# A change to a kernel

A Trainium2 kernel in raw Bass. Each change is traced through the code before it is run; then its result is given, and at the end why.

## The inputs

From the reference program:

~~~python
D_MODEL = 1024
BATCH = 1
SEQ = 2048
DEPTH = 1
POOL_WINDOWS = (2, 4, 8, 16)
POOL_GROUPS = 4
POOL_GROUP_DIM = D_MODEL // 8
POOL_WIDTH = POOL_GROUPS * POOL_GROUP_DIM
HEAD_DIM = 64
ATT_PATTERNS = ((128, 1), (512, 4), (2048, 16))
HEADS_PER_GROUP = 4
N_ATT_HEADS = HEADS_PER_GROUP * len(ATT_PATTERNS)
ATT_WIDTH = N_ATT_HEADS * HEAD_DIM
ATT_OUT_WIDTH = HEADS_PER_GROUP * HEAD_DIM
ALIBI_MAX_BIAS = 8.0
ATT_BLOCK = 128
IN_WIDTH = POOL_WIDTH + 3 * ATT_WIDTH + 2 * D_MODEL
N_EXPERT_GROUPS = 4
EXPERTS_PER_GROUP = 8
N_EXPERTS = N_EXPERT_GROUPS * EXPERTS_PER_GROUP
EXPERT_TOPK = 2
D_EXPERT = D_MODEL // 2
MOE_BLOCK = 128
RMS_EPS = 1e-6
kernel_name = 'hybrid_pool_dilated_attn_hmoe_block'
_drawn_inputs = setup_inputs
def setup_inputs(seed: int = 0) -> dict:
    key = jax.random.key(seed)
    ks = jax.random.split(key, 24)
    f32 = jnp.float32
    L, D = DEPTH, D_MODEL
    def nrm(k, shape, scale):
        return jax.random.normal(k, shape, f32) * scale
    return {
        'x': nrm(ks[0], (BATCH, SEQ, D), 1.0),
        'c': nrm(ks[1], (BATCH, D), 1.0),
        'w_ada': nrm(ks[2], (L, D, 6 * D), 0.5 * D ** -0.5),
        'b_ada': nrm(ks[3], (L, 6 * D), 0.02),
        'g_pre_mix': 1.0 + nrm(ks[4], (L, D), 0.02),
        'g_post_mix': 1.0 + nrm(ks[5], (L, D), 0.02),
        'g_pre_ffn': 1.0 + nrm(ks[6], (L, D), 0.02),
        'g_post_ffn': 1.0 + nrm(ks[7], (L, D), 0.02),
        'w_in': nrm(ks[8], (L, D, IN_WIDTH), D ** -0.5),
        'w_pool_group': nrm(ks[9], (L, POOL_GROUPS, POOL_GROUP_DIM, POOL_GROUP_DIM), POOL_GROUP_DIM ** -0.5),
        'pool_scale': 1.0 + nrm(ks[10], (L, POOL_WIDTH), 0.02),
        'w_branch_pool': nrm(ks[11], (L, POOL_WIDTH, D), POOL_WIDTH ** -0.5),
        'w_branch_att': nrm(ks[12], (L, ATT_OUT_WIDTH, D), ATT_OUT_WIDTH ** -0.5),
        'w_out': nrm(ks[13], (L, D, D), D ** -0.5),
        'w_group_router': nrm(ks[14], (L, D, N_EXPERT_GROUPS), D ** -0.5),
        'b_group_router': nrm(ks[15], (L, N_EXPERT_GROUPS), 0.01),
        'w_expert_router': nrm(ks[16], (L, D, N_EXPERTS), D ** -0.5),
        'b_expert_router': nrm(ks[17], (L, N_EXPERTS), 0.01),
        'w_exp_gate': nrm(ks[18], (L, N_EXPERTS, D, D_EXPERT), D ** -0.5),
        'w_exp_up': nrm(ks[19], (L, N_EXPERTS, D, D_EXPERT), D ** -0.5),
        'w_exp_down': nrm(ks[20], (L, N_EXPERTS, D_EXPERT, D), D_EXPERT ** -0.5),
    }
def setup_inputs(seed=0):
    import zlib
    import numpy as np
    out = dict(_drawn_inputs(seed))
    spreads = {}
    factors = {'g_post_ffn': 8.0, 'b_group_router': 4.119, 'b_expert_router': 3.374}
    for name, (base, spread) in spreads.items():
        noise = np.random.default_rng([zlib.crc32(name.encode()), seed]).standard_normal(out[name].shape)
        drawn = base * np.exp(spread * noise) if base else spread * noise
        out[name] = jnp.asarray(drawn.astype(out[name].dtype))
    for name, factor in factors.items():
        out[name] = (out[name] * factor).astype(out[name].dtype)
    return out
~~~

## The kernel

This version passes the check below. Parts that the changes do not touch are left out, as marked.

~~~python
from contextlib import ExitStack
import concourse.bass as bass
from concourse import mybir
P = 128
D = 1024
SEQ = 2048
KD = D // P
TILES = SEQ // P
TG = SEQ // 512
POOL_WINDOWS = (2, 4, 8, 16)
POOL_TILES = len(POOL_WINDOWS)
HEADS = 12
# ... lines 13 to 19 left out
DE = 512
KE = DE // P
NB = 64
SUM_TILES = 20
NR = EG + NE
ADA_PAIR, ROW_PAIR, CUT_PAIR, ZERO_PAIR, QK_PAIR = 2, 11, 12, 14, 15
KP_MIX = POOL_TILES + 2
EARLY_K = 5
CUT, CUT_RAW = 512, 4
# ... lines 29 to 35 left out
ds = bass.ds
class Chain:
    def __init__(self, eng, sem):
        self.eng, self.sem, self.at, self.n = eng, sem, 0, 0
    def link(self, ins):
        self.n += 1
        ins.then_inc(self.sem, 1)
        self.eng.wait_ge(self.sem, self.at + self.n)
    def turn(self, at):
        self.at, self.n = at, 0
class Scope:
# ... lines 47 to 49 left out
    def sb(self, name, shape, dt=F32):
        return self.ctx.enter_context(self.nc.sbuf_tensor(f"{self.name}_{name}", shape, dt))
    def ps(self, name, shape, dt=F32):
        return self.ctx.enter_context(self.nc.psum_tensor(f"{self.name}_{name}", shape, dt))
    def sem(self, name):
        self.sems.append(self.nc.alloc_semaphore(f"{self.name}_{name}"))
        return self.sems[-1]
# ... lines 57 to 59 left out
def project(nc, x, c, g_pre_mix, ident, w_in, w_ada, h_hi, h_lo, proj, b_ada, gains, mod_dram, y_sum, w_branch_pool, w_branch_att, w_out,
            branch_cut, out_cut, first_qk):
    COLS, RING, XBUF, G = 2 * D, 3, 8, 2
    GROUPS, QUARTERS, WIDE = TILES // G, 4, G * P
    FIRST_GATE = GATE_TILE // 2
    X_FIRST, HALF = 3, KD // 2
    assert IN_TILES // 2 - FIRST_GATE == KD
    with ExitStack() as ctx:
# ... lines 68 to 86 left out
        summed = [s.sem(f"summed{i}") for i in range(2)]
# ... lines 88 to 93 left out
        ada_rows, ada_cols = s.sb("rows", [3 * KD, P]), s.sb("cols", [P, 3 * KD])
        shift, scale = s.sb("shift", [P, KD]), s.sb("scale", [P, KD])
        eps = s.sb("eps", [P, 1])
        ms, root, rstd = s.sb("ms", [P, TILES]), s.sb("root", [P, TILES]), s.sb("rstd", [P, TILES])
        c_loaded, rows_loaded = s.sem("c_loaded"), s.sem("rows_loaded")
        chunk_loaded = [s.sem(f"chunk_loaded{r}") for r in range(RING)]
# ... lines 100 to 115 left out
        def chunk(k):
            r = k % RING
# ... lines 118 to 121 left out
        def x_landed(eng, t):
            eng.wait_ge(x_loaded[t % XBUF], 16 * (t // XBUF + 1))
# ... lines 124 to 129 left out
        def later_rows(n):
            t, cols = n * CUT // D, ds(n * CUT % D, CUT)
            if t < POOL_TILES:
                return w_branch_pool[0, ds(t * P, P), cols]
            return w_branch_att[0, ds((t - POOL_TILES) * P, P), cols] if t < KP_MIX else w_out[0, ds((t - KP_MIX) * P, P), cols]
        def later_cut(n, part):
            t, cols = n * CUT // D, ds(n * CUT % D, CUT)
            return branch_cut[part, ds(t * P, P), cols] if t < KP_MIX else out_cut[part, ds((t - KP_MIX) * P, P), cols]
# ... lines 138 to 141 left out
        with nc.Block() as block:
            @block.sync
            def _(sp):
# ... lines 145 to 158 left out
                for k in range(KD):
                    if k >= RING:
                        sp.wait_ge(chunk_used, k - RING + 1)
                    sp.dma_start(chunk(k), ada[:, k, 0:COLS]).then_inc(chunk_loaded[k % RING], 16)
# ... lines 163 to 171 left out
                for t in range(4, TILES):
# ... lines 173 to 181 left out
                for j in range(1, PAIRS):
# ... lines 183 to 205 left out
                    if j >= ZERO_PAIR:
                        for n in range(4 * (j - ZERO_PAIR), 4 * (j - ZERO_PAIR) + 4):
                            sp.dma_start(y_sum[ds(n * P, P), :], zero).then_inc(sum_zeroed, 16)
# ... lines 209 to 216 left out
            def _(act):
                def weight_high(j, u):
                    act.wait_ge(loaded[u], 16 * j + 16)
                    act.wait_ge(summed[u], TG * j + TG)
                    nc.scalar.activation(w_hi[:, u, :, :], raw[:, u, :, :], ACT.Copy).then_inc(hi_ready[u], 1)
                def mean_square(t):
# ... lines 223 to 225 left out
                    nc.scalar.activation(sq, x_tile(t), ACT.Square, accum_out=ms[:, t:t + 1]).then_inc(squared, 1)
# ... lines 227 to 269 left out
            def _(pe):
                for u in range(2):
                    pe.sem_inc(summed[u], TG)
# ... lines 273 to 278 left out
                def pair_of_tiles(j):
                    for u in range(2):
                        pe.wait_ge(lo_ready[u], j + 1)
                        for tg in range(TG):
                            pe.wait_ge(taken[u], TG * j + tg + 1)
                            for k in range(KD):
                                mm = three(u, tg, k)
                            mm.then_inc(summed[u], 1)
                def turn(step):
# ... lines 288 to 294 left out
                    for k in range(2):
                        for m in range(G):
                            tr = pe.transpose(turn_bank(step)[:, k, ds(m * P, P)], x_tile(G * g + m)[:, ds((2 * q + k) * P, P)],
                                              ident[:, :])
                    tr.then_inc(turned, 1)
                def first_pair(u, tg, first, last):
                    pe.wait_ge(lo_ready[u], 1)
                    pe.wait_ge(h_lo_ready, 2 * tg + 2)
                    for k in range(KD):
                        mm = three(u, tg, k)
                        for step in range(first + (last - first) * k // KD, first + (last - first) * (k + 1) // KD):
                            turn(step)
                    mm.then_inc(summed[u], 1)
                pe.wait_ge(rows_loaded, 32)
                pe.transpose(bias_cols, ada_rows[:, :], ident[0:3 * KD, 0:3 * KD]).then_inc(cols_turned, 1)
# ... lines 310 to 313 left out
                for half in range(2):
                    for m in range(2):
                        for i in range(HALF):
                            mm = pe.matmul(mod_cols(half, m)[:, i:i + 1], mod_acc[:, ds((KD * m + HALF * half + i) * P, P)], ones[:, :],
                                           start=True, stop=True)
                    mm.then_inc(mod_summed, 1)
# ... lines 320 to 344 left out
            def _(dve):
# ... lines 346 to 368 left out
                def add_chunk(k):
                    dve.wait_ge(chunk_loaded[k % RING], 16 * (k // RING + 1))
# ... lines 371 to 415 left out
                def take(j, u, dilation):
                    view = out[:, u, :].rearrange("p (r m) -> p m r", r=dilation)
                    per = 512 // dilation
                    for tg in range(TG):
                        dve.wait_ge(summed[u], TG * j + TG + tg + 1)
# ... lines 421 to 445 left out
                for j in range(first, PAIRS):
# ... lines 447 to 466 left out
                    if j == ROW_PAIR - 1:
                        dve.wait_ge(bias_loaded, 16)
                        for n in range(8):
                            cols = ds(n * 512, 512)
                            dve.wait_ge(row_summed, n + 1)
                            dve.tensor_tensor(mod_row[:, cols], psum[0:1, 0, n % TG, :], mod_row[:, cols], ALU.add).then_inc(row_added, 1)
                        dve.wait_ge(row_added, 8)
def constants(nc, ident):
    with ExitStack() as ctx:
        s = Scope(nc, ctx, "const")
        zeroed, ready = s.sem("zeroed"), s.sem("ready")
        with nc.Block() as block:
            @block.gpsimd
            def _(pool):
                pool.memset(ident[:, :], 0.0).then_inc(zeroed, 1)
                pool.wait_ge(zeroed, 1)
                pool.affine_select(out=ident[:, :], in_=ident[:, :], compare_op=ALU.not_equal, fill=1.0,
# ... lines 484 to 487 left out
def attend(nc, proj, ident, att, branch_cut, w_pool_group, pool_scale, wb_hi, wb_lo, wg, scale, pooled,
           w_group_router, w_expert_router, b_group_router, b_expert_router, wr, rbias, first_qk):
    units = []
    for g, dilation in enumerate(DILATIONS):
        blocks_of_residue = TILES // dilation
        width = P if blocks_of_residue == 1 else 2 * P
        step = 512 // width
        for pair in range(PAIRS_OF_GROUP):
            for b in range(0, TILES, step):
# ... lines 497 to 504 left out
    with ExitStack() as ctx:
        s = Scope(nc, ctx, "att")
        second_qk, v_raw = s.sb("second_qk", [P, 2, SEQ]), s.sb("v_raw", [P, 2, SEQ])
        v = s.sb("v", [P, 2, TILES, P])
# ... lines 509 to 517 left out
        p_turn = s.ps("p_turn", [P, 2, 512])
# ... lines 519 to 532 left out
        def copy_turn(eng, copy, turn, a, dst):
            eng.wait_ge(turned[a], turn + 1)
            copy(dst, p_turn[:, a, :]).then_inc(copied[a], 1)
        def v_dst(q, half, a):
            return v[:, q % 2, ds(8 * half + 4 * a, 4), :].rearrange("p b f -> p (b f)")
        def copy_v(eng, copy, n, a):
            q = pair_of[n]
            if n in v_half_at:
                if q >= 2:
                    eng.wait_ge(weighed, last_of[q - 2] + 1)
                copy_turn(eng, copy, turn_of[n] - 1, a, v_dst(q, v_half_at[n], a))
        def copy_probs(eng, copy, n, a):
            if n >= 2:
                eng.wait_ge(weighed, n - 1)
            copy_turn(eng, copy, turn_of[n], a, probs_dst(n, a))
        with nc.Block() as block:
            @block.sync
            def _(sp):
# ... lines 551 to 568 left out
                for n, (g, pair, b, step, width) in enumerate(units):
# ... lines 570 to 574 left out
                    per = TILES // dilation
# ... lines 576 to 586 left out
            def _(pool):
# ... lines 588 to 601 left out
                for q in range(6):
# ... lines 603 to 605 left out
                    for a in range(2):
                        head = HPG * g + 2 * pair + a
                        slope = 2.0 ** (-8.0 * (head + 1) / HEADS) * DILATIONS[g]
                        src = dist_own if DILATIONS[g] == TILES else dist
                        w = src.shape[1]
# ... lines 611 to 616 left out
            def _(pe):
                def scores(n):
# ... lines 619 to 624 left out
                    for m in range(step):
                        blk = b + m
                        before = max(blk - 1, 0) if width == 2 * P else blk
                        for a in range(2):
                            part = ds(64 * a, 64)
                            if width == 2 * P and blk == 0:
                                for half in range(2):
                                    mm = pe.matmul(p_score[:, n % 2, a, ds(half * P, P)], qk(q, 0)[part, 0:P],
                                                   qk(q, 1)[part, 0:P], start=True, stop=True)
                                continue
                            mm = pe.matmul(p_score[:, n % 2, a, ds(m * width, width)],
                                           qk(q, 0)[part, ds(blk * P, P)],
                                           qk(q, 1)[part, ds(before * P, width)], start=True, stop=True)
                    mm.then_inc(scored, 1)
                def turn(index, tile):
                    for a in range(2):
                        if index:
                            pe.wait_ge(copied[a], index)
                        for m in range(4):
                            tr = pe.transpose(p_turn[:, a, ds(m * P, P)], tile(a, m), ident[:, :])
# ... lines 645 to 653 left out
                def weigh(n):
# ... lines 655 to 661 left out
                    for a in range(2):
                        for m in range(step):
                            for half in range(halves):
                                blk = max(b + m + half + 1 - halves, 0)
                                mm = pe.matmul(p_out[:, n % 2, ds((m * 2 + a) * 64, 64)],
                                               probT[:, n % 2, a, ds((m * halves + half) * P, P)],
                                               v[:, q % 2, blk, ds(64 * a, 64)], start=(half == 0), stop=(half == halves - 1))
                    mm.then_inc(weighed, 1)
# ... lines 670 to 680 left out
            def _(act):
# ... lines 682 to 693 left out
                copy = lambda d, x: nc.scalar.activation(d, x, ACT.Copy)
                exps(0)
                copy_v(act, copy, 0, 0)
                exps(1)
                for n in range(N):
                    copy_probs(act, copy, n, 0)
                    if n + 1 < N:
                        copy_v(act, copy, n + 1, 0)
# ... lines 702 to 704 left out
            def _(dve):
                def soft(n):
# ... lines 707 to 714 left out
                    first = width == P or b % (TILES // DILATIONS[g]) == 0
# ... lines 716 to 747 left out
def out_tile(pe, bank, z_hi, z_lo, t, wo_hi, wo_lo, late_hi, late_lo, k, cols):
    m_hi, m_lo = merged_tile(z_hi, t)[:, k, :], merged_tile(z_lo, t)[:, k, :]
    w_hi, w_lo = (wo_hi[:, k, cols], wo_lo[:, k, cols]) if k < EARLY_K else (late_hi[:, k - EARLY_K, cols], late_lo[:, k - EARLY_K, cols])
    pe.matmul(bank, m_hi, w_hi, start=(k == 0), stop=False)
    pe.matmul(bank, m_hi, w_lo, start=False, stop=False)
    return pe.matmul(bank, m_lo, w_hi, start=False, stop=(k == KD - 1))
def merge(nc, proj, att, ident, w_hi, w_lo, wg, scale, pooled, z_hi, z_lo, out_cut, wo_hi, wo_lo, merged, y):
# ... lines 755 to 758 left out
    DUOS = TILES // 2
    RP, RA, BANKS = 14, 5, 4
    AHEAD = 2
    with ExitStack() as ctx:
# ... lines 763 to 779 left out
        late_loaded = [s.sem(f"late_loaded{k}") for k in range(EARLY_K, KD)]
# ... lines 781 to 787 left out
        p_turn = lambda n: n if n < KD else 2 * n - KD + 1
# ... lines 789 to 799 left out
        with nc.Block() as block:
# ... lines 801 to 860 left out
            def _(pool):
# ... lines 862 to 865 left out
                pool.wait_ge(y_summed, p_turn(UNITS - 1) + 1)
                for k in range(EARLY_K, KD):
                    for i, w in enumerate((w_hi, w_lo)):
                        pool.dma_start(w[:, k - EARLY_K, :], out_cut[i, ds(k * P, P), :]).then_inc(late_loaded[k - EARLY_K], 16)
            @block.tensor
            def _(pe):
# ... lines 872 to 879 left out
                def turn(p):
# ... lines 881 to 883 left out
                    for k in range(KA):
                        for i in range(2):
                            tr = pe.transpose(y[:, 1, ds((p % 2) * 512 + (2 * k + i) * P, P)], o[:, p % 2, i, ds(k * P, P)], ident[:, :])
                    tr.then_inc(o_turned, 1)
                def branch(n, index, k0, k1, in_hi, in_lo):
                    c, d = divmod(n, KD)
                    if index >= BANKS:
                        pe.wait_ge(y_taken, index - BANKS + 1)
                    cols, bank = ds(d * P, P), y_bank(index)
                    for k in range(k0, k1):
                        x_hi, x_lo = in_hi[:, c % 2, k - k0, :], in_lo[:, c % 2, k - k0, :]
                        pe.matmul(bank, w_hi[:, k, cols], x_hi, start=(k == k0), stop=False)
                        pe.matmul(bank, w_hi[:, k, cols], x_lo, start=False, stop=False)
                        mm = pe.matmul(bank, w_lo[:, k, cols], x_hi, start=False, stop=(k == k1 - 1))
                    mm.then_inc(y_summed, 1)
                mix_pooled(0, range(KP))
                for n, phase, d in steps_of_stage():
# ... lines 901 to 904 left out
                    if phase < CHUNKS:
                        if d == 0:
                            pe.wait_ge(z_lo_ready, KP * (phase + 1))
                        branch(n + KD, p_turn(n + KD), 0, KP, z_hi, z_lo)
# ... lines 909 to 916 left out
                for ks in (range(EARLY_K), range(EARLY_K, KD)):
                    for t in range(AHEAD):
                        for half in range(2):
                            cols = ds(half * 512, 512)
                            for k in ks:
                                if k >= EARLY_K:
                                    pe.wait_ge(late_loaded[k - EARLY_K], 32)
                                out_tile(pe, y[:, t, cols], z_hi, z_lo, t, wo_hi, wo_lo, w_hi, w_lo, k, cols)
# ... lines 925 to 966 left out
            def _(dve):
# ... lines 968 to 1002 left out
                def apply_p(n):
                    gate = gate_p[:, n % RP, :]
                    dve.wait_ge(p_gated, n + 1)
                    dve.wait_ge(y_summed, p_turn(n) + 1)
                    dve.tensor_tensor(gate, y_bank(p_turn(n)), gate, ALU.mult).then_inc(y_taken, 1)
# ... lines 1008 to 1033 left out
LAST = TILES - 1
# ... lines 1035 to 1061 left out
    chain.link(dve.tensor_tensor(c["both"][:, tiles, :], pick[:, 0, tiles, :], pick[:, 1, tiles, :], ALU.add))
    for t in range(first, end):
        chain.link(dve.tensor_tensor(c["prefix"][:, t + 1, :], c["prefix"][:, t, :], c["both"][:, t, :], ALU.add))
def mix_out(nc, x, merged, pooled, z_hi, z_lo, wo_hi, wo_lo, late_hi, late_lo, y, mod_dram, ident, wr, rbias, x1_dram, h_dram, logits,
            choice):
    with ExitStack() as ctx:
# ... lines 1068 to 1089 left out
        with nc.Block() as block:
            @block.sync
            def _(sp):
# ... lines 1093 to 1106 left out
                for t in range(2, TILES):
                    if t + 2 < TILES:
# ... lines 1109 to 1111 left out
            def _(act):
# ... lines 1113 to 1118 left out
                def squares(src, wait, col, squared, rooted, count):
                    act.wait_ge(*wait)
                    if count >= 3:
                        act.wait_ge(recips, 2 * (count - 2))
                    nc.scalar.activation(sq[:, :], src, ACT.Square, accum_out=ms[:, col:col + 1]).then_inc(squared, 1)
                    act.wait_ge(squared, count)
                    nc.scalar.activation(root[:, col:col + 1], ms[:, col:col + 1], ACT.Sqrt, scale=1.0 / D,
                                         bias=eps[:, 0:1]).then_inc(rooted, 1)
                split(2)
                split(3)
                for t in range(TILES + 1):
                    if t >= 1:
# ... lines 1131 to 1133 left out
                        squares(x1[:, u % 3, :], (x1_ready, t), 2 + u % 2, x_squared, x_rooted, t)
                        act.dma_start(x1_dram[ds(u * P, P), :], x1[:, u % 3, :]).then_inc(x1_stored[u % 3], 16)
                    if t < TILES:
                        squares(y[:, t % 2, :], (y_half, 2 * t + 2), t % 2, y_squared, y_rooted, t + 1)
                    if t + 4 < TILES:
# ... lines 1139 to 1143 left out
                for i in range(3):
                    act.wait_ge(x1_stored[i], 16 * len(range(i, TILES, 3)))
                for i in range(2):
                    act.wait_ge(h_stored[i], 16 * TILES // 2)
            @block.gpsimd
            def _(pool):
# ... lines 1150 to 1159 left out
                for t in range(LAST + 1):
# ... lines 1161 to 1167 left out
                    if t + 4 < TILES:
                        low(t + 4)
            @block.tensor
            def _(pe):
                def product(t, half):
                    bank = y[:, t % 2, ds(half * 512, 512)]
                    cols = ds(half * 512, 512)
# ... lines 1175 to 1177 left out
                    for k in range(KD):
                        mm = out_tile(pe, bank, z_hi, z_lo, t, wo_hi, wo_lo, late_hi, late_lo, k, cols)
                    mm.then_inc(y_half, 1)
                def turn(t):
# ... lines 1182 to 1184 left out
                    for k in range(KD):
                        tr = pe.transpose(turned_h[:, ds(k * P, P)], h[:, t % 2, ds(k * P, P)], ident[:, :])
                    tr.then_inc(h_turned, 1)
                def route(t):
# ... lines 1189 to 1191 left out
                    for k in range(KD):
                        mm = pe.matmul(p_logit[:, t % 2, 0:NR], hT[:, k, :], wr[:, k, :], start=(k == 0), stop=(k == KD - 1))
                    mm.then_inc(logit_summed, 1)
                pe.sem_inc(y_half, 4)
                for t in range(1, TILES + 1):
                    if t < TILES - 1:
                        product(t + 1, 0)
                    turn(t - 1)
                    if t < TILES - 1:
# ... lines 1201 to 1203 left out
            def _(dve):
# ... lines 1205 to 1233 left out
                for t in range(TILES):
# ... lines 1235 to 1254 left out
def load_part(eng, g, e, raw_gu, raw_d, w_gate, w_up, w_down, loaded):
    if g < GU:
        half, kp = divmod(g, 4)
        for m, w in enumerate((w_gate, w_up)):
            eng.dma_start(raw_gu[:, g, m, :, :], w[0, ds(e, 1), ds(kp * 2 * P, 2 * P), ds(half * H2, H2)]
                          .rearrange("e (k p) f -> p (e k) f", p=P)).then_inc(loaded, 16)
    else:
        eng.dma_start(raw_d[:, g - GU, :], w_down[0, ds(e, 1), ds((g - GU) * P, P), :].rearrange("e p f -> p (e f)")
                      ).then_inc(loaded, 16)
H2 = DE // 2
GU, PARTS = 8, 12
def x1_part(t, raw_gu, raw_d):
    return raw_gu[:, t, :, :, :].rearrange("p m k f -> p (m k f)") if t < GU else raw_d[:, t - GU, :]
def route(nc, logits, choice, ident, table, slot_rows, slot_place, slot_share, raw_gu, raw_d, w_gate, w_up, w_down):
    L, T2 = TILES, 2
    with ExitStack() as ctx:
# ... lines 1271 to 1280 left out
        gmax, top, pick, both, prefix = (choice[n] for n in ("gmax", "top", "pick", "both", "prefix"))
# ... lines 1282 to 1289 left out
        index, index2 = s.sb("index", [P, T2 * L], I32), s.sb("index2", [P, T2 * L], I32)
# ... lines 1291 to 1301 left out
        with nc.Block() as block:
# ... lines 1303 to 1323 left out
            def _(pe):
# ... lines 1325 to 1330 left out
                for n in range(T2 * L):
# ... lines 1332 to 1335 left out
                    mm = pe.matmul(p_rows[:, 0:2 * NB], is_low[:, n, :], value[:, n, :], start=(n == 0), stop=(n == T2 * L - 1))
                mm.then_inc(rows_summed, 1)
                pe.wait_ge(entries_ready, 1)
                for r in range(3):
                    mm = pe.matmul(p_table[0:1, ds(r * (NB + 1), NB + 1)], entries[:, r:r + 1], ident[0:NB + 1, 0:NB + 1],
                                   start=True, stop=True)
                mm.then_inc(table_turned, 1)
            @block.sync
            def _(sp):
                for g in range(PARTS):
                    load_part(sp, g, 0, raw_gu, raw_d, w_gate, w_up, w_down, first_loaded)
                sp.wait_ge(first_loaded, 16 * (2 * GU + KE))
# ... lines 1348 to 1360 left out
            def _(dve):
                chain = Chain(dve, steps)
                tt = dve.tensor_tensor
                choose(dve, chain, logits, choice, TILES - BATCH, TILES)
# ... lines 1365 to 1396 left out
                chain.link(dve.tensor_scalar(index[:, :], flat, P - 1, None, ALU.bitwise_and))
                dve.tensor_copy(slot_low[:, :], index[:, :]).then_inc(index_ready, 1)
# ... lines 1399 to 1409 left out
                dve.scalar_tensor_tensor(out=cmp[:, 1, :], in0=begin[every, :], scalar=row_of[every, 0:1], in1=some[every, :],
                                         op0=ALU.is_equal, op1=ALU.mult)
                chain.link(dve.scalar_tensor_tensor(out=cmp[:, 2, :], in0=begin[every, :], scalar=row_of[every, 0:1],
                                                    in1=some[every, :], op0=ALU.is_le, op1=ALU.mult))
                chain.link(dve.tensor_reduce(entries[:, :], cmp[:, :, :], AX.X, ALU.add))
                dve.tensor_scalar(entries[:, 2:3], entries[:, 2:3], -1.0, None, ALU.add).then_inc(entries_ready, 1)
                dve.wait_ge(rows_summed, 1)
                dve.tensor_scalar(slot_rows[:, 0:NB], p_rows[:, 0:NB], -1.0, 0.0, ALU.add, ALU.max).then_inc(rows_ready, 1)
                dve.tensor_copy(slot_share[:, :], p_rows[:, ds(NB, NB)]).then_inc(rows_ready, 1)
                dve.tensor_copy(found[:, :], p_rows[:, 0:NB]).then_inc(rows_ready, 1)
                chain.link(dve.tensor_scalar(place[:, :], p_rows[:, 0:NB], 0.0, dummy[:, 0:1], ALU.is_equal, ALU.mult))
                dve.wait_ge(rows_ready, 3)
                dve.scalar_tensor_tensor(out=slot_place[:, :], in0=place[:, :], scalar=-1.0, in1=found[:, :],
                                         op0=ALU.add, op1=ALU.add).then_inc(rows_ready, 1)
                dve.wait_ge(table_turned, 1)
                chain.link(dve.tensor_copy(table[:, 0:3, :].rearrange("o r b -> o (r b)"), p_table[0:1, 0:3 * (NB + 1)]))
                dve.memset(table[:, 1, 0:1], 0).then_inc(table_ready, 1)
                dve.tensor_copy(table[:, 3, 0:1], now[0:1, NE - 1:NE]).then_inc(table_ready, 1)
                dve.wait_ge(rows_ready, 4)
# ... lines 1429 to 1439 stand in the diff
        act_g = s.sb("act_g", [P, 2, H2])
# ... lines 1441 to 1447 stand in the diff
        p_gu = s.ps("p_gu", [P, 2, 2, 512])
        p_y = s.ps("p_y", [P, 2, 512])
        part_loaded = [s.sem(f"part_loaded{g}") for g in range(PARTS)]
        hi_ready = [s.sem(f"hi_ready{g}") for g in range(PARTS)]
        lo_ready = [s.sem(f"lo_ready{g}") for g in range(PARTS)]
        used = [s.sem(f"used{g}") for g in range(PARTS)]
        turned = [s.sem(f"turned{i}") for i in range(2)]
        hi_taken = [s.sem(f"hi_taken{i}") for i in range(2)]
        lo_taken = [s.sem(f"lo_taken{i}") for i in range(2)]
        silu_ready = [s.sem(f"silu_ready{i}") for i in range(2)]
        hid_ready = [s.sem(f"hid_ready{i}") for i in range(2)]
        row_ready, row_seen, gathered, place_ready, first_ready, turn_seen, added, scattered, y_ready, x1_loaded = (s.sem(n) for n in (
# ... lines 1460 to 1473 stand in the diff
            count = entry(eng, 3, 0, NB)
            with eng.Fori(0, NB) as b:
                with eng.If(b < count):
                    body(b)
            return count
        def raw_part(g):
            return raw_gu[:, g, :, :, :] if g < GU else raw_d[:, g - GU, :]
        def hi_part(g):
            return hi_gu[:, g, :, :, :] if g < GU else hi_d[:, g - GU, :]
        def lo_part(g):
            return lo_gu[:, g, :, :, :] if g < GU else lo_d[:, g - GU, :]
        def cut_high(act, g, n, b):
            act.wait_ge(part_loaded[g], (32 if g < GU else 16) * n)
            if b is not None:
                act.wait_ge(used[g], b + 1)
            nc.scalar.activation(hi_part(g), raw_part(g), ACT.Copy).then_inc(hi_ready[g], 1)
        def cut_low(dve, g, n, b):
            dve.wait_ge(hi_ready[g], n)
            if b is not None:
                dve.wait_ge(used[g], b + 1)
            dve.tensor_tensor(lo_part(g), raw_part(g), hi_part(g), ALU.subtract).then_inc(lo_ready[g], 1)
        with nc.Block() as block:
            @block.sync
            def _(sp):
                def load(e, before):
                    for g in range(PARTS):
                        sp.wait_ge(lo_ready[g], before)
                        load_part(sp, g, e, raw_gu, raw_d, w_gate, w_up, w_down, part_loaded[g])
                for g in range(PARTS):
                    sp.sem_inc(part_loaded[g], 32 if g < GU else 16)
                def reload(b):
                    with sp.If(entry(sp, 1, b, 1) > 0):
# ... lines 1506 to 1530 stand in the diff
                    pool.wait_ge(turned[1], 2 * b + 3)
                    pool.tensor_copy(row[:, :], slot_rows[:, ds(b, 1)]).then_inc(row_ready, 1)
                    pool.wait_ge(row_ready, b + 1)
                    pool.sem_inc(row_seen, 1)
                    pool.indirect_dma_start(out=xg[:, :], out_offset=None, in_=h_dram,
                                            in_offset=bass.IndirectOffsetOnAxis(ap=row[:, 0:1], axis=0)).then_inc(gathered, 16)
                def add_to_sum(rows):
                    pool.indirect_dma_start(out=y_sum, out_offset=bass.IndirectOffsetOnAxis(ap=rows[:, 0:1], axis=0),
                                            in_=ys[:, :], in_offset=None, compute_op=ALU.add).then_inc(added, 16)
                def scatter(b):
                    pool.wait_ge(added, 16 * b + 16)
                    pool.sem_inc(scattered, 1)
                    pool.tensor_copy(place[:, :], slot_place[:, ds(b, 1)]).then_inc(place_ready, 1)
                    pool.wait_ge(place_ready, b + 1)
                    pool.wait_ge(y_ready, b + 2)
                    pool.sem_inc(turn_seen, 1)
                    add_to_sum(place)
                def block_of(b):
                    gather(b + 2)
                    scatter(b)
                pool.memset(eps[:, :], EPS).then_inc(eps_ready, 1)
                pool.memset(ys[:, :], 0.0).then_inc(first_ready, 1)
# ... lines 1553 to 1559 left out
            def _(pe):
                pe.sem_inc(turned[1], 4)
                def turn(half, tiles, src, count):
                    pe.wait_ge(lo_taken[half], count)
                    for m in range(tiles):
                        tr = pe.transpose(p_turn[:, half, ds(m * P, P)], src(m), ident[:, :])
# ... lines 1566 to 1573 left out
                def block_of(b):
                    n = entry(pe, 2, b, NE) + 1
                    def gate_up(half, kp):
                        g = 4 * half + kp
                        pe.wait_ge(lo_ready[g], n)
                        for k in range(2):
                            for m in range(2):
                                mm = three(p_gu[:, half, m, 0:H2], xT_hi[:, 2 * kp + k, :], xT_lo[:, 2 * kp + k, :],
                                           hi_gu[:, g, m, k, :], lo_gu[:, g, m, k, :], kp + k == 0, kp == 3 and k == 1)
                        mm.then_inc(used[g], 1)
                    def down(k):
                        pe.wait_ge(lo_ready[GU + k], n)
                        for half in range(2):
                            cols = ds(half * 512, 512)
                            mm = three(p_y[:, half, :], hT_hi[:, k, :], hT_lo[:, k, :], hi_d[:, k, cols], lo_d[:, k, cols],
                                       k == 0, k == KE - 1)
                        mm.then_inc(used[GU + k], 1)
# ... lines 1591 to 1595 left out
                    for kp in range(4):
                        if kp == 2:
                            pe.wait_ge(lo_taken[1], 2 * b + 2)
                        gate_up(0, kp)
                    pe.wait_ge(hid_ready[1], b + 1)
                    gate_up(1, 0)
                    gate_up(1, 1)
                    turn_h(0)
                    gate_up(1, 2)
                    gate_up(1, 3)
                    turn_x(0, b + 1)
                    pe.wait_ge(lo_taken[0], 2 * b + 3)
                    pe.wait_ge(y_ready, b + 1)
                    down(0)
                    turn_h(1)
                    down(1)
                    turn_x(1, b + 1)
                    pe.wait_ge(lo_taken[1], 2 * b + 3)
                    down(2)
                    down(3)
# ... lines 1616 to 1621 stand in the diff
                def take_high(half, dst, n_tiles, count):
                    act.wait_ge(turned[half], count + (4 if half else 0))
                    copy(dst, p_turn[:, half, 0:n_tiles * P]).then_inc(hi_taken[half], 1)
                def take_x(half, b):
                    take_high(half, xT_hi[:, ds(4 * half, 4), :].rearrange("p k c -> p (k c)"), 4, 2 * b + 1)
                def block_of(b):
                    new = entry(act, 1, b + 1, 1)
                    n = entry(act, 2, b + 1, NE) + 1
                    def cuts(parts):
                        with act.If(new > 0):
                            for g in parts:
                                cut_high(act, g, n, b)
                    def silu(half):
                        act.wait_ge(used[4 * half + 3], b + 1)
                        nc.scalar.activation(act_g[:, half, :], p_gu[:, half, 0, 0:H2], ACT.Silu).then_inc(silu_ready[half], 1)
                    def take_h(half):
                        take_high(half, hT_hi[:, ds(2 * half, 2), :].rearrange("p k c -> p (k c)"), 2, 2 * b + 2)
                    silu(0)
                    cuts(range(0, 2))
                    take_h(0)
                    cuts(range(2, 3))
                    silu(1)
                    take_x(0, b + 1)
                    take_h(1)
                    cuts(range(3, 4))
                    take_x(1, b + 1)
                    cuts(range(4, PARTS))
                    act.wait_ge(used[PARTS - 1], b + 1)
                    act.wait_ge(scattered, b + 1)
                    nc.scalar.activation(ys[:, :], p_y[:, :, :].rearrange("p a c -> p (a c)"), ACT.Copy,
                                         scale=slot_share[:, ds(b, 1)]).then_inc(y_ready, 1)
                for g in range(PARTS):
                    cut_high(act, g, 1, None)
                    if g == 1:
                        take_x(0, 0)
                        take_x(1, 0)
                by_blocks(act, block_of)
# ... lines 1659 to 1673 stand in the diff
                for u in range(2):
                    dve.sem_inc(hid_ready[u], 1)
                    dve.sem_inc(lo_taken[u], 1)
                def take_low(half, dst, hi, n_tiles, count):
                    dve.wait_ge(hi_taken[half], count)
                    dve.tensor_tensor(dst, p_turn[:, half, 0:n_tiles * P], hi, ALU.subtract).then_inc(lo_taken[half], 1)
                def flat(t, k, n):
                    return t[:, ds(k, n), :].rearrange("p k c -> p (k c)")
                def take_x(half, b):
                    take_low(half, flat(xT_lo, 4 * half, 4), flat(xT_hi, 4 * half, 4), 4, 2 * b + 1)
                def block_of(b):
                    new = entry(dve, 1, b + 1, 1)
                    n = entry(dve, 2, b + 1, NE) + 1
                    def cuts(parts):
                        with dve.If(new > 0):
                            for g in parts:
                                cut_low(dve, g, n, b)
                    def multiply(half):
                        dve.wait_ge(silu_ready[half], b + 1)
                        dve.wait_ge(used[4 * half + 3], b + 1)
                        dve.tensor_tensor(hid[:, half, :], p_gu[:, half, 1, 0:H2], act_g[:, half, :], ALU.mult
                                          ).then_inc(hid_ready[half], 1)
                    def take_h(half):
                        take_low(half, flat(hT_lo, 2 * half, 2), flat(hT_hi, 2 * half, 2), 2, 2 * b + 2)
                    multiply(0)
                    cuts(range(0, 2))
                    take_h(0)
                    cuts(range(2, 3))
                    multiply(1)
                    take_x(0, b + 1)
                    take_h(1)
                    cuts(range(3, 4))
                    take_x(1, b + 1)
                    cuts(range(4, PARTS))
                for g in range(PARTS):
                    cut_low(dve, g, 1, None)
                    if g == 1:
                        take_x(0, 0)
                        take_x(1, 0)
# ... lines 1713 to 1730 stand in the diff
    def dram(name, shape, dt=F32):
        return nc.dram_tensor(name, shape, dt).ap()
    mod_dram = dram("modulation", (1, 4 * D))
    proj = dram("projected", (IN_TILES * P, SEQ))
    att = dram("attended", (len(DILATIONS), SEQ, HPG * ROW))
    merged = dram("merged", (D, SEQ))
    x1_dram = dram("x_mixed", (SEQ, D))
    h_dram = dram("h_moe", (SEQ, D))
    y_sum = dram("y_sum", (SUM_TILES * P, D))
    branch_cut = dram("branch_cut", (2, KP_MIX * P, D))
    out_cut = dram("out_cut", (2, D, D))
    with ExitStack() as ctx:
        def top(name, shape, dt=F32, side="left"):
            return ctx.enter_context(nc.sbuf_tensor(name, shape, dt, side=side))
        ident = top("ident", [P, P])
        constants(nc, ident)
        ahead = ExitStack()
        first_qk = ahead.enter_context(nc.sbuf_tensor("first_qk", [P, 2, SEQ], F32, side="right"))
        with ExitStack() as mixer:
            h_hi = mixer.enter_context(nc.sbuf_tensor("h_hi", [P, KD, SEQ], F32R))
            h_lo = mixer.enter_context(nc.sbuf_tensor("h_lo", [P, KD, SEQ], F32R))
            project(nc, x, c, g_pre_mix, ident, w_in, w_ada, h_hi, h_lo, proj, b_ada, (g_post_mix, g_pre_ffn, g_post_ffn), mod_dram, y_sum, w_branch_pool,
# ... lines 1753 to 1755 left out
        logits = top("logits", [P, TILES, NR])
        with ExitStack() as mixed:
            def mid(name, shape, dt=F32):
                return mixed.enter_context(nc.sbuf_tensor(name, shape, dt))
# ... lines 1760 to 1763 left out
            attend(nc, proj, ident, att, branch_cut, w_pool_group, pool_scale, wb_hi, wb_lo, wg, scale, pooled,
                   w_group_router, w_expert_router, b_group_router, b_expert_router, wr, rbias, first_qk)
            ahead.close()
            with ExitStack() as late:
                def right(name, shape):
                    return late.enter_context(nc.sbuf_tensor(name, shape, F32R, side="right"))
                y = late.enter_context(nc.psum_tensor("y", [P, 2, D], F32))
                wo_hi, wo_lo = right("wo_hi", [P, EARLY_K, D]), right("wo_lo", [P, EARLY_K, D])
                z_hi, z_lo = right("z_hi", [P, 2, POOL_TILES, 512]), right("z_lo", [P, 2, POOL_TILES, 512])
                merge(nc, proj, att, ident, wb_hi, wb_lo, wg, scale, pooled, z_hi, z_lo, out_cut, wo_hi, wo_lo, merged, y)
                choice = {n: mid(f"choice_{n}", shape)[tuple(slice(None) for _ in shape)] for n, shape in (
                    ("iota_e", [P, NE]), ("gmax", [P, TILES]), ("gtmp", [P, TILES, EG]), ("sel", [P, TILES]), ("el", [P, BATCH, NE]),
                    ("etmp", [P, BATCH, NE]), ("top", [P, 2, TILES]), ("pick", [P, 2, TILES, NE]), ("both", [P, TILES, NE]),
                    ("prefix", [P, TILES + 1, NE]))}
                mix_out(nc, x, merged, pooled, z_hi, z_lo, wo_hi, wo_lo, wb_hi, wb_lo, y, mod_dram, ident, wr, rbias, x1_dram, h_dram,
                        logits, choice)
            raw_gu, raw_d = top("raw_gu", [P, GU, 2, 2, H2], side="right"), top("raw_d", [P, KE, D], side="right")
            route(nc, logits, choice, ident, table, slot_rows, slot_place, slot_share, raw_gu, raw_d, w_exp_gate, w_exp_up, w_exp_down)
        experts(nc, table, slot_rows, slot_place, slot_share, ident, h_dram, raw_gu, raw_d, w_exp_gate, w_exp_up, w_exp_down,
                y_sum, x1_dram, mod_dram[0:1, ds(3 * D, D)], out)
# ... lines 1784 to 1786 left out
def kernel(**inputs):
# ... lines 1788 to 1792 left out
    for name in _INS:
        a = np.ascontiguousarray(inputs[name])
        arrays[f"in_{name}"] = a
        args[name] = nc.dram_tensor(f"in_{name}", a.shape, mybir.dt.from_np(a.dtype), kind="ExternalInput").ap()
# ... lines 1797 to 1800 left out
~~~

## The check

Each version is built for the chip and then run in the instruction-level simulator with its race detector on. The run must end, and the outputs must be finite and agree with the reference within bounds. A version can fail by a data race, a semaphore race, a deadlock, NaN or inf, wrong values, a read of memory that it has not written, or a refusal by the build. The simulator fills memory that was never written with NaN and refuses most reads of bytes that still belong to an earlier tile. The race detector takes semaphore waits and drains, with what follows from them, as order. Queue order serves between TensorE's matmuls and transposes, except in the row-tile case below; on another engine it does not order a compute instruction's write after an earlier compute instruction's read, whatever the distance. It also counts as data races, when nothing orders them, two engines on one PSUM bank and 32-partition quadrant, reads included; two matmuls from different row tiles of one tiling mode into one bank and quadrant; and two Pool instructions in which different Q7 cores both read or both write the same 16 partitions, the cores being counted from each operand's start partition. A wait on an engine's compute instruction covers its earlier compute instructions. Most reads of SBUF or PSUM bytes last written under another tensor's name are refused, padding included.

## Change 1, to the kernel above

~~~diff
--- before.py
+++ after.py
@@ -1429,11 +1429,15 @@
                 dve.wait_ge(table_ready, 2)
 def experts(nc, table, slot_rows, slot_place, slot_share, ident, h_dram, raw_gu, raw_d, w_gate, w_up, w_down, y_sum, x1_dram,
             gate_dram, out):
-    RING = 8
+    BY_PE = range(1, TILES - 1, 2)
+    BY_DVE = [t for t in range(TILES) if t not in BY_PE]
     with ExitStack() as ctx:
         s = Scope(nc, ctx, "moe")
-        hi_gu, lo_gu = s.sb("hi_gu", [P, GU, 2, 2, H2], F32R), s.sb("lo_gu", [P, GU, 2, 2, H2], F32R)
-        hi_d, lo_d = s.sb("hi_d", [P, KE, D], F32R), s.sb("lo_d", [P, KE, D], F32R)
+        with ExitStack() as weights:
+            lo_gu, hi_d, lo_d = (weights.enter_context(nc.sbuf_tensor(f"moe_{n}", shape, F32R)) for n, shape in (
+                ("lo_gu", [P, GU, 2, 2, H2]), ("hi_d", [P, KE, D]), ("lo_d", [P, KE, D])))
+        y_all = s.sb("y_all", [P, TILES, D])
+        hi_gu = s.sb("hi_gu", [P, GU, 2, 2, H2], F32R)
         row, place, spare = s.sb("row", [P, 1], I32), s.sb("place", [P, 1], I32), s.sb("spare", [P, 1], I32)
         xg = s.sb("xg", [P, D])
         xT_hi, xT_lo = s.sb("xT_hi", [P, KD, P], F32R), s.sb("xT_lo", [P, KD, P], F32R)
@@ -1441,7 +1445,7 @@
         hid = s.sb("hid", [P, 2, H2])
         hT_hi, hT_lo = s.sb("hT_hi", [P, KE, P], F32R), s.sb("hT_lo", [P, KE, P], F32R)
         ys = s.sb("ys", [P, D])
-        y_more = s.sb("y_more", [P, RING - 1, D])
+        x1_late = s.sb("x1_late", [P, TILES - PARTS, D])
         mod, eps = s.sb("mod", [P, D]), s.sb("eps", [P, 1])
         ms, root, rstd = s.sb("ms", [P, TILES]), s.sb("root", [P, TILES]), s.sb("rstd", [P, TILES])
         p_turn = s.ps("p_turn", [P, 2, 512])
@@ -1460,14 +1464,14 @@
             "row_ready", "row_seen", "gathered", "place_ready", "first_ready", "turn_seen", "added", "scattered", "y_ready", "x1_loaded"))
         mod_loaded, eps_ready, warmed, squared, rooted, recips, scaled, summed = (s.sem(n) for n in (
             "mod_loaded", "eps_ready", "warmed", "squared", "rooted", "recips", "scaled", "summed"))
-        y_loaded = [s.sem(f"y_loaded{i}") for i in range(RING)]
-        y_stored = [s.sem(f"y_stored{i}") for i in range(RING)]
-        late_loaded = [s.sem(f"late_loaded{t}") for t in range(PARTS, TILES)]
+        y_loaded = [s.sem(f"y_loaded{t}") for t in range(TILES)]
+        y_stored, evicted, pe_added = s.sem("y_stored"), s.sem("evicted"), s.sem("pe_added")
         def y_tile(t):
-            i = t % RING
-            return y_more[:, i - 1, :] if i else ys[:, :]
-        def y_landed(eng, t):
-            eng.wait_ge(y_loaded[t % RING], 16 * (t // RING + 1))
+            return y_all[:, t, :]
+        def x1_tile(t):
+            return x1_part(t, raw_gu, raw_d) if t < PARTS else x1_late[:, t - PARTS, :]
+        def sum_bank(j):
+            return (p_gu[:, 0, :, :], p_gu[:, 1, :, :], p_y[:, :, :])[j % 3]
         def entry(eng, r, b, top):
             return eng.value_load(table[0:1, r, ds(b, 1)], min_val=0, max_val=top)
         def by_blocks(eng, body):
@@ -1506,25 +1510,22 @@
                         load(entry(sp, 0, b, NE - 1), entry(sp, 2, b, NE))
                 sp.dma_start(mod[:, :], gate_dram.partition_broadcast(P)).then_inc(mod_loaded, 16)
                 count = by_blocks(sp, reload)
+                sp.dma_start(x1_late[:, :, :], x1_dram[PARTS * P:TILES * P, :].rearrange("(t p) d -> p t d", p=P)).then_inc(x1_loaded, 16)
                 cut = entry(sp, 2, NB, NE) + 1
                 for g in range(PARTS):
                     sp.wait_ge(lo_ready[g], cut)
                     sp.dma_start(x1_part(g, raw_gu, raw_d), x1_dram[ds(g * P, P), :]).then_inc(x1_loaded, 16)
-                def load_y(t):
-                    sp.dma_start(y_tile(t), y_sum[ds(t * P, P), :]).then_inc(y_loaded[t % RING], 16)
                 sp.wait_ge(added, 16 * count + 16)
-                for t in range(RING):
-                    load_y(t)
                 for t in range(TILES):
-                    sp.wait_ge(summed, t + 1)
-                    sp.dma_start(out[0, ds(t * P, P), :], y_tile(t)).then_inc(y_stored[t % RING], 16)
-                    if t < TILES - PARTS:
-                        sp.dma_start(x1_part(t, raw_gu, raw_d), x1_dram[ds((PARTS + t) * P, P), :]).then_inc(late_loaded[t], 16)
-                    if 1 <= t and t - 1 + RING < TILES:
-                        sp.wait_ge(y_stored[(t - 1) % RING], 16 * ((t - 1) // RING + 1))
-                        load_y(t - 1 + RING)
-                for i in range(RING):
-                    sp.wait_ge(y_stored[i], 16 * len(range(i, TILES, RING)))
+                    sp.dma_start(y_tile(t), y_sum[ds(t * P, P), :]).then_inc(y_loaded[t], 16)
+                late = [t + 1 if t in BY_PE else t - 1 if t - 1 in BY_PE else t for t in range(TILES)]
+                for t in late:
+                    if t in BY_PE:
+                        sp.wait_ge(evicted, BY_PE.index(t) + 1)
+                    else:
+                        sp.wait_ge(summed, BY_DVE.index(t) + 1)
+                    sp.dma_start(out[0, ds(t * P, P), :], y_tile(t)).then_inc(y_stored, 16)
+                sp.wait_ge(y_stored, 16 * TILES)
             @block.gpsimd
             def _(pool):
                 def gather(b):
@@ -1616,6 +1617,26 @@
                 for half in range(2):
                     turn_x(half, 0)
                 by_blocks(pe, block_of)
+                def x1_in(j):
+                    for half in range(2):
+                        cols = ds(half * 512, 512)
+                        pe.matmul(sum_bank(j)[:, half, :], ident[:, :], x1_tile(BY_PE[j])[:, cols], start=True, stop=False)
+                def y_in(j):
+                    t = BY_PE[j]
+                    pe.wait_ge(scaled, t + 1)
+                    for half in range(2):
+                        cols = ds(half * 512, 512)
+                        mm = pe.matmul(sum_bank(j)[:, half, :], ident[:, :], y_tile(t)[:, cols], start=False, stop=True)
+                    mm.then_inc(pe_added, 1)
+                pe.wait_ge(warmed, 1)
+                pe.wait_ge(x1_loaded, 16 * PARTS + 16)
+                for j in range(len(BY_PE) + 2):
+                    if j < len(BY_PE):
+                        if j >= 3:
+                            pe.wait_ge(evicted, j - 2)
+                        x1_in(j)
+                    if j >= 2:
+                        y_in(j - 2)
             @block.scalar
             def _(act):
                 copy = lambda dst, src: nc.scalar.activation(dst, src, ACT.Copy)
@@ -1659,15 +1680,26 @@
                 act.wait_ge(eps_ready, 1)
                 nc.scalar.activation(root[:, 0:1], eps[:, :], ACT.Sqrt).then_inc(warmed, 1)
                 act.wait_ge(warmed, 1)
-                for t in range(TILES):
-                    y_landed(act, t)
+                def squares(t):
+                    act.wait_ge(y_loaded[t], 16)
                     if t >= 2:
                         act.wait_ge(squared, t - 1)
-                    nc.scalar.activation(p_gu[:, t % 2, :, :].rearrange("p m c -> p (m c)"), y_tile(t), ACT.Square,
+                    nc.scalar.activation(hi_gu[:, t % 2, :, :, :].rearrange("p m k f -> p (m k f)"), y_tile(t), ACT.Square,
                                          accum_out=ms[:, t:t + 1]).then_inc(squared, 1)
                     act.wait_ge(squared, t + 1)
                     nc.scalar.activation(root[:, t:t + 1], ms[:, t:t + 1], ACT.Sqrt, scale=1.0 / D,
                                          bias=eps[:, 0:1]).then_inc(rooted, 1)
+                def evict(t):
+                    j = BY_PE.index(t)
+                    act.wait_ge(pe_added, j + 1)
+                    copy(y_tile(t), sum_bank(j).rearrange("p a c -> p (a c)")).then_inc(evicted, 1)
+                for t in range(TILES):
+                    squares(t)
+                    if t - 4 in BY_PE:
+                        evict(t - 4)
+                for t in range(TILES - 4, TILES):
+                    if t in BY_PE:
+                        evict(t)
             @block.vector
             def _(dve):
                 dve.sem_inc(y_ready, 1)
@@ -1713,18 +1745,17 @@
                 by_blocks(dve, block_of)
                 def add(t):
                     dve.wait_ge(scaled, t + 1)
-                    if t >= PARTS:
-                        dve.wait_ge(late_loaded[t - PARTS], 16)
-                    dve.tensor_tensor(y_tile(t), y_tile(t), x1_part(t % PARTS, raw_gu, raw_d), ALU.add).then_inc(summed, 1)
+                    dve.tensor_tensor(y_tile(t), y_tile(t), x1_tile(t), ALU.add).then_inc(summed, 1)
                 dve.wait_ge(mod_loaded, 16)
-                dve.wait_ge(x1_loaded, 16 * PARTS)
+                dve.wait_ge(x1_loaded, 16 * PARTS + 16)
                 for t in range(TILES):
                     dve.wait_ge(rooted, t + 1)
                     dve.reciprocal(rstd[:, t:t + 1], root[:, t:t + 1]).then_inc(recips, 1)
                     dve.wait_ge(recips, t + 1)
                     dve.scalar_tensor_tensor(out=y_tile(t), in0=y_tile(t), scalar=rstd[:, t:t + 1],
                                              in1=mod[:, :], op0=ALU.mult, op1=ALU.mult).then_inc(scaled, 1)
-                    add(t)
+                    if t in BY_DVE:
+                        add(t)
 def build(nc, x, c, w_ada, b_ada, g_pre_mix, g_post_mix, g_pre_ffn, g_post_ffn, w_in, w_pool_group, pool_scale,
           w_branch_pool, w_branch_att, w_out, w_group_router, b_group_router, w_expert_router, b_expert_router,
           w_exp_gate, w_exp_up, w_exp_down, out):
~~~

### Trace

1. Hunks in order.
   - Sets: `BY_PE = range(1, TILES - 1, 2)` is 1, 3, ..., 13 (7 tiles). `BY_DVE` is 0, 2, ..., 14, 15 (9 tiles).
   - `lo_gu`, `hi_d`, `lo_d` come from an inner stack that closes at once. `y_all` and then `hi_gu` follow. `y_more` goes and `x1_late` comes.
   - Semaphores: `y_loaded` ×16, `y_stored`, `evicted`, `pe_added`. `late_loaded` goes. New helpers are `x1_tile` and `sum_bank` (over `p_gu`, `p_y`).
   - sync: one load of `x1_late`, 16 loads of y with no ring, and stores in the order `late`.
   - tensor: identity matmuls `x1_in` and `y_in`.
   - scalar: squares go to `hi_gu`, plus `evict`.
   - vector: `add` runs only for `BY_DVE`, and `x1_loaded` is awaited to 208.

2. Space. `lo_gu` is 8·2·2·256·4 = 32768 bytes, and `hi_d` and `lo_d` are 16384 each, 65536 in all. `y_all` is 16·1024·4 = 65536. After the inner stack closes, `y_all` takes those same bytes and `hi_gu` starts behind them. The previous total of those weights plus `y_more` was 96 + 28 KiB; now it is 96 + 16 KiB, so there is no growth. The three handles are used after their stack closes. They still name fixed addresses; whether the builder objects to this is not on the page.

3. Can a y load overwrite weights still being read? SP issues the loads after `sp.wait_ge(added, 16 * count + 16)`. The last `added` comes from the scatter that waited for `y_ready` ≥ b + 2. ACT gives that increment after `act.wait_ge(used[PARTS - 1], b + 1)`. `used[11]` sits on the last matmul of `down(3)`, which covers earlier PE reads of `lo_gu`, `hi_d` and `lo_d`. PE's remaining work touches no weights.

4. Can a weight cut still write there? SP waited for `lo_ready[g]` ≥ `cut` for all 12 parts, with `cut = entry(sp, 2, NB, NE) + 1`. Each `cut_low` waited for `hi_ready`, so DVE's writes of `lo_*` and ACT's writes of `hi_d` are both behind that wait. The first reader of `y_all` is the square, after `y_loaded[t]` ≥ 16, so the bytes then belong to `y_all`.

5. `hi_gu` as square scratch. The view `hi_gu[:, t % 2, :, :, :]` flattens to 1024 elements, like `y_tile(t)`. PE's reads of it are closed by ACT's own wait on `used[11]`. DVE's `cut_low` reads are closed through `lo_ready` → SP → `y_loaded[t]`. Reuse of a slot at t = 2 waits for `squared` ≥ 1, and at t = 15 for ≥ 14, so square t−2 is finished. The output is F32R but the accumulator `ms` is F32. The scratch value is never read.

6. `x1_late`. The source is rows 1536 to 2047 as p, t, d with t = 4, and the destination is [128, 4, 1024] with partitions in dim 0. One DMA gives 16 and the twelve others 192, so the total is 208 = `16 * PARTS + 16`. Both PE and DVE wait for this full total, so mixed completion among the 13 DMAs does not matter. The raw parts are overwritten only after `lo_ready` reaches `cut`, which covers the last reads of raw data by DVE and, through `hi_ready`, by ACT.

7. PSUM before the first `x1_in`. j = 0 writes `p_gu[:, 0]`, j = 1 `p_gu[:, 1]`, j = 2 `p_y`. ACT's readers (silu and the `ys` copy) precede `warmed` in its stream, and PE waits for `warmed` ≥ 1. DVE's `multiply(0)` and `multiply(1)` read `p_gu[:, half, 1]`. In the last block PE waited for `lo_taken[1]` ≥ 2b + 3. That counter starts at 1 and gets 2 from `take_x(1, 0)`, so in block 0 value 3 is `take_h(1)`, which DVE issues after both multiplies. The banks are free.

8. Matmul operands. `ident` is F32 [128, 128], the moving part F32 [128, 512], and the output one bank of 512 fp32. `sum_bank(j)[:, half, :]` selects exactly one bank for `p_gu` and for `p_y`. The PSUM page of the Trainium skill says a `first_mm` clears bits over its whole bank. The groups open at once (j, j−1, j−2) are in three different pairs of banks, so no group loses its bits. With `start=True` on x1 and `start=False` on y the result is x1 + y, and fp32 operands keep the precision.

9. Order around a PE tile, t = 1. ACT square reads `y_tile(1)`; `rooted` ≥ 2 lets DVE scale in place; `scaled` ≥ 2 lets `y_in(0)` read; `pe_added` ≥ 1 lets ACT evict into `y_tile(1)`; `evicted` ≥ 1 lets SP store. ACT's own read before its own write is closed by `act.wait_ge(squared, t + 1)`. DVE does not add this tile.

10. Is there a cycle between PE and ACT?
    - PE: j = 2 does `x1_in(2)` then `y_in(0)`. j = 3 waits for `evicted` ≥ 1 and then does `x1_in(3)`, `y_in(1)`.
    - ACT: t = 5 evicts tile 1 and needs `pe_added` ≥ 1, given at j = 2 with `scaled` ≥ 2. t = 7 evicts tile 3 and needs `pe_added` ≥ 2, given at j = 3 once `evicted` is 1, which t = 5 gave.
    - Last: j = 6 waits for `evicted` ≥ 4, from tile 7 at t = 11. j = 7 and j = 8 do `y_in(5)` and `y_in(6)`. t = 15 evicts tile 11, and the tail evicts tile 13 with `pe_added` ≥ 7.
    - Of PE's and ACT's signals DVE waits here only on `rooted`, which never needs an eviction beyond those. The chain ends.

11. Bank reuse. `x1_in(3)` writes bank pair 0 after `evicted` ≥ 1, the read of j = 0. `x1_in(6)` needs ≥ 4, the read of j = 3. PE and ACT never share a bank without order.

12. SP's order `late`: t = 0 → 0, 1 → 2, 2 → 1, 3 → 4, ..., 13 → 14, 14 → 13, 15 → 15. It is a permutation. `summed` counts only DVE tiles, and `BY_DVE.index(15) + 1` = 9 equals the number of adds. `y_stored` is awaited only at 256, its total.

13. Removed waits. `late_loaded` went with the late reloads over `raw_gu`, and the ring's `y_stored` waits went with the ring. Each y tile has its own slot, so nothing is reloaded. `ys` now serves only the scatter. DVE's in-place add still waits for its own `scaled`.

14. Weighing. The riskiest access is the load of `y_all` over `lo_gu`, `hi_d` and `lo_d`. It is closed by `sp.wait_ge(added, 16 * count + 16)` together with the `lo_ready[g]` waits. Next is `x1_in` into `p_gu`, closed by `warmed` and by PE's earlier wait on `lo_taken[1]`. What remains is the builder's view of handles whose stack has closed. The forecast is a pass.

Verdict before the run: it passes the check (chance of passing: 86 in 100).

### Result

The version passed the check. It also gave the right result on a Trainium2 chip.

## Why change 1 passed

A near version failed with a data race:

~~~text
PsumBankConflict: PSUM bank conflict (core 0): Activation WRITE(moe_p_turn) and the earlier DVE READ(moe_p_turn) both use PSUM bank 1, partitions 0-31, and nothing orders them: the earlier instruction is DVE instruction #1714 and engine Activation is only synchronized with DVE instructions through #1713.
Prior Instruction I-10125 : DVE TensorTensor wait:S[moe_hi_taken1]>=R[DVE_tmp_10109] out=[dt.float32r@moe_xT_lo_set+512:[[1024, 128], [1, 512]]] in=[dt.float32@moe_p_turn_set+512:[[1024, 128], [1, 512]], dt.float32r@moe_xT_hi_set+512:[[1024, 128], [1, 512]]] op=AluOpType.subtract  update:S[moe_lo_taken1]++1
[cut]
~~~

From that version to this one:

~~~diff
--- before.py
+++ after.py
@@ -1685,5 +1685,5 @@
                     if t >= 2:
                         act.wait_ge(squared, t - 1)
-                    nc.scalar.activation(p_turn[:, :, :].rearrange("p a c -> p (a c)"), y_tile(t), ACT.Square,
+                    nc.scalar.activation(hi_gu[:, t % 2, :, :, :].rearrange("p m k f -> p (m k f)"), y_tile(t), ACT.Square,
                                          accum_out=ms[:, t:t + 1]).then_inc(squared, 1)
                     act.wait_ge(squared, t + 1)
~~~

The easiest break is the scratch for ACT's squares. The kernel before the change wrote it to `p_gu`, but PE now sums there, so it had to move. In the near version it moved to `p_turn`. The message names DVE's subtract into `moe_xT_lo`, a read of `moe_p_turn` that increments `moe_lo_taken1`. That is `take_x(1, ...)`, likely the last block's.

Nothing orders it before the square. PE's last wait, `pe.wait_ge(lo_taken[1], 2 * b + 3)`, reaches only `take_h(1)`. The later `cuts(range(4, PARTS))` runs only under `dve.If(new > 0)`, so SP's `lo_ready` waits need not cover it. ACT was synchronized through #1713, and the read is #1714.

Here the square writes `hi_gu[:, t % 2, ...]`. PE's reads of `hi_gu` end before `act.wait_ge(used[PARTS - 1], b + 1)`. DVE's reads in `cut_low` end before SP's `sp.wait_ge(lo_ready[g], cut)`, which precedes the loads behind `act.wait_ge(y_loaded[t], 16)`. `act.wait_ge(squared, t - 1)` frees the slot used two tiles earlier.

The deciding rule is in the message and the PSUM page: two engines on one bank and 32-partition quadrant need an order. SBUF scratch escapes the bank rule, but still needs its old readers finished.

The trace in hindsight. The forecast was right. Step 5 decided it: it closes both readers of `hi_gu` and the two-slot reuse. Step 7 closes the same kind of risk for `p_gu`, since value 3 of `lo_taken[1]` is `take_h(1)`, after both multiplies. That wait does not reach the last `take_x(1, ...)`, which is harmless only because nothing new touches `p_turn`; the trace does not say so. Step 2 left open, as unknown builder behaviour, the use of `lo_gu`, `hi_d` and `lo_d` after their stack closes; the passing build settles that for this program.

To carry over. When scratch moves to a buffer that an earlier phase used, list that buffer's last reader and last writer on every engine and check that a wait or an explicit drain reaches that exact instruction, not an earlier increment of the same semaphore or one inside a branch that may be skipped.
